# A change to a kernel

A Trainium2 kernel in raw Bass. Each change is traced through the code before it is run; then its result is given, and at the end why.

## The inputs

From the reference program:

~~~python
D_MODEL = 1024
BATCH = 1
SEQ = 256
DEPTH = 2
F32 = jnp.float32
RMS_EPS = 1e-6
NEG = -1e30
N_ATTN_HEADS = 8
ATTN_HEAD_DIM = 64
ATTN_WIDTH = N_ATTN_HEADS * ATTN_HEAD_DIM
REL_BUCKETS = 32
REL_MAX_DIST = 1024
SSD_HEADS = 24
SSD_HEAD_DIM = 64
SSD_INNER = SSD_HEADS * SSD_HEAD_DIM
SSD_GROUPS = 4
SSD_STATE = 128
SSD_CONV = 4
SSD_CHUNK = 128
SSD_XBC = SSD_INNER + 2 * SSD_GROUPS * SSD_STATE
SWA_KV_HEADS = 2
SWA_WINDOW = 128
SWA_BLOCK = 128
GDN_HEADS = 12
GDN_HEAD_DIM = 128
GDN_INNER = GDN_HEADS * GDN_HEAD_DIM
GDN_CONV = 4
GDN_CHUNK = 64
MOBA_BLOCK = 256
MOBA_TOPK = 3
MOBA_QBLOCK = 128
FFN_DIM = 2816
FFN_CONV = 3
MIX_WIDTH = SSD_INNER + ATTN_WIDTH
AB_SIZES = (SSD_INNER, SSD_XBC, SSD_HEADS, ATTN_WIDTH, SWA_KV_HEADS * ATTN_HEAD_DIM, SWA_KV_HEADS * ATTN_HEAD_DIM)
AB_COLS = sum(AB_SIZES)
AB_SPLITS = tuple(int(v) for v in np.cumsum(AB_SIZES)[:-1])
CD_COLS = sum(CD_SIZES)
CD_SPLITS = tuple(int(v) for v in np.cumsum(CD_SIZES)[:-1])
~~~

The reference program's inputs, by name, type and shape:

~~~text
x: float32 [1, 256, 1024]
c: float32 [1, 1024]
rel_bias: float32 [32, 8]
norm_w: float32 [2, 4, 1024]
ada_w: float32 [2, 1024, 6144]
ada_b: float32 [2, 6144]
ab_w_in: float32 [1, 1024, 4888]
ab_w_out: float32 [1, 2048, 1024]
ssd_conv_w: float32 [1, 4, 2560]
ssd_conv_b: float32 [1, 2560]
ssd_dt_bias: float32 [1, 24]
ssd_a_log: float32 [1, 24]
ssd_d: float32 [1, 24]
ssd_norm_w: float32 [1, 1536]
swa_sinks: float32 [1, 8]
cd_w_in: float32 [1, 1024, 7704]
cd_w_out: float32 [1, 2048, 1024]
gdn_conv_w: float32 [1, 4, 4608]
gdn_dt_bias: float32 [1, 12]
gdn_a_log: float32 [1, 12]
gdn_norm_w: float32 [1, 128]
ffn_w_up: float32 [2, 1024, 5632]
ffn_conv_w: float32 [2, 3, 5632]
ffn_conv_b: float32 [2, 5632]
ffn_w_down: float32 [2, 2816, 1024]
~~~

## The kernel

This version passes the check below. Parts that the changes do not touch are left out, as marked.

~~~python
from contextlib import ExitStack
import numpy as np
import concourse.bass as bass
from concourse import mybir
F32 = mybir.dt.float32
F32R = mybir.dt.float32r
ACT = mybir.ActivationFunctionType
ALU = mybir.AluOpType
AX = mybir.AxisListType
ds = bass.ds
P = 128
D_MODEL, SEQ = 1024, 256
DT = D_MODEL // P
NB = SEQ // P
AH, AD = 8, 64
SSD_H, SSD_P, SSD_G = 24, 64, 4
HPG = SSD_H // SSD_G
GH, GD, GC = 12, 128, 64
# ... lines 19 to 30 left out
PARTS, UNITS = layout()
# ... lines 32 to 34 left out
ADA_GROUPS = [range(m, m + 4) for m in range(52, 72, 4)] + [range(m, m + 2) for m in range(72, ADA_UNITS, 2)]
ADA_SUMMED = range(4 * ADA_QUADS, ADA_UNITS)
ADA_MID = (*range(20, 24), *range(28, 32))
ADA_RINGS = {range(0, 16): 8, range(16, 36): 4, range(36, 52): 4, range(52, 72): 8, range(72, 80): 4, range(80, 92): 6, range(92, 96): 8}
PRM, PRM_COLS = {}, 0
for _name, _rows in (("c", 8), ("ada_b", 96), ("norm", 64), ("conv0_w", 80), ("conv0_b", 20), ("ssd_norm", 12),
                     ("conv1_w", 144), ("gdn_norm", 1), ("up_w", 264), ("up_b", 88)):
    PRM[_name] = PRM_COLS
    PRM_COLS += _rows
PRM_G = -(-PRM_COLS // P)
ROW = {"dt_bias0": 0, "a_log0": 24, "d": 48, "sinks": 72, "dt_bias1": 80, "a_log1": 92}
ROW_COLS = 104
# ... lines 47 to 53 stand in the diff
def constants():
    c = np.zeros((P, CST_COLS), np.float32)
    p, f = np.arange(P)[:, None], np.arange(P)[None, :]
    put = lambda name, v: c.__setitem__((slice(None), slice(CST[name], CST[name] + v.shape[1])), v)
    put("ident", np.eye(P))
    put("ident_wrap", np.eye(P)[:, :64])
    put("ones", np.ones((P, P)))
# ... lines 61 to 67 stand in the diff
    for lv in range(LEVELS):
        b = 1 << lv
        m = (s // (2 * b) == t // (2 * b)) & (s // b % 2 == 0) & (t // b % 2 == 1)
        c[:, CST["level"] + lv * GC:CST["level"] + (lv + 1) * GC] = m
    put("ident_chunk", s == t)
    put("pick", np.broadcast_to(np.arange(255) == 127, (P, 255)))
    put("eps", np.full((P, 1), EPS_COL))
    return c
def bucket_rows():
    starts = [0, 1, 2, 3, 4, 5, 6, 7, 8, 9, 10, 11, 12, 13, 14, 15, 16, 21, 27, 35, 46, 59, 77, 99, 128, 166, 216]
    r = np.zeros((33, 2, 384), np.float32)
    for v in range(2):
# ... lines 80 to 86 left out
def build(nc, w_dram, ada_dram, x_dram, prm_dram, row_dram, cst_dram, bucket_dram, rel_dram, scratch, out_dram):
    with ExitStack() as ctx:
        sem = lambda name: ctx.enter_context(nc.semaphore(name))
        cursor = [-(-nc.sbuf_base // 32) * 32]
        def sb(name, shape, dt=F32, at=None):
            size = int(np.prod(shape[1:])) * 4
            off = cursor[0] if at is None else at
            t = nc.alloc_sbuf_tensor_at(name, [P] + list(shape[1:]), dt, offset=off)
            if at is None:
                cursor[0] += -(-size // 32) * 32
            return t
# ... lines 98 to 101 left out
        KB = 1024
# ... lines 103 to 115 left out
        at_hi, at_lo = region(22 * KB), region(22 * KB)
        a_hi = sb("a_hi", [P, 22, SEQ], F32R, at=at_hi)
        a_lo = sb("a_lo", [P, 22, SEQ], F32R, at=at_lo)
        arena = region(78 * KB)
# ... lines 120 to 123 left out
        ada_ssd = sb("ada_ssd", [P, 4, 8, P], at=at_hi)
# ... lines 125 to 141 left out
        yv = sb("yv", [P, 2, SEQ], at=arena + 26 * KB)
        prod = sb("prod", [P, 2, SEQ], at=arena + 28 * KB)
        prm_rows = sb("prm_rows", [P, PRM_G, P], at=arena + 20 * KB)
        bucket = sb("bucket", [P, 2, 384], at=arena + 24 * KB)
        rel = sb("rel", [P, 8], at=arena + 20 * KB + PRM_G * 512)
        bias_vec = sb("bias_vec", [P, 2, 384], at=arena + 27 * KB)
        dt_rows = sb("dt_rows", [P, SEQ], at=arena + 60 * KB)
        v_rows = sb("v_rows", [P, SEQ], at=arena + 61 * KB)
        scores = sb("scores", [P, AH, 384], at=at_hi)
        probs_t = sb("probs_t", [P, 4, 384], at=at_hi + 12 * KB)
        att_q = sb("att_q", [P, 4, SEQ], at=at_lo)
# ... lines 153 to 159 stand in the diff
        h_in = sb("h_in", [P, 1536], at=arena + 52 * KB)
        xd = sb("xd", [P, 1536], at=arena + 58 * KB)
        lmat = sb("lmat", [P, 2, 4, P], at=arena + 64 * KB)
        mmat = sb("mmat", [P, 2, 4, P], at=arena + 68 * KB)
        cexp = sb("cexp", [P, 2, 4, P], at=arena + 72 * KB)
        y_ssd = sb("y_ssd", [P, ZT, SEQ], at=at_lo)
        y_sq = sb("y_sq", [P, 4, 3, SEQ], at=arena + 64 * KB)
        group_rms = sb("group_rms", [P, 256], at=arena + 76 * KB)
        group_inv = sb("group_inv", [P, 256], at=arena + 77 * KB)
        y_mix = sb("y_mix", [P, ZT, SEQ], at=arena)
        NS = NB * GH
# ... lines 171 to 176 left out
        inv = sb("inv", [P, NS, GC], at=at_hi + 12 * KB)
        step_y = sb("step_y", [P, NS, GC], at=at_hi)
# ... lines 179 to 181 left out
        q_sq = sb("q_sq", [P, 3, 2, SEQ], at=at_hi + 8 * KB)
        k_junk = sb("k_junk", [P, 4, GD], at=at_hi)
        resid = sb("resid", [P, 2, 2, 4, GD], at=at_hi)
        v_new = sb("v_new", [P, 2, 3, 4, GD], at=at_lo)
        o_tok = sb("o_tok", [P, NB, GH, GD], at=extra)
        o_sq = sb("o_sq", [P, 3, 4, GD], at=at_hi + 8 * KB)
        o_t = sb("o_t", [P, 3, 4, P], at=arena)
        PB = [ctx.enter_context(nc.psum_tensor(f"proj{i}", [P, 512], F32)) for i in range(4)]
        AB = [ctx.enter_context(nc.psum_tensor(f"acc{i}", [P, 512], F32)) for i in range(4)]
        BANKS = PB + AB
        ada_ps = AB[3]
        def C(name, a=0, n=None, p0=0, p1=P):
            n = n or 128
            return cst[p0:p1, CST[name] + a:CST[name] + a + n]
        EPS = cst[:, CST["eps"]:CST["eps"] + 1]
        acc = lambda k: AB[k // 2][:, (k % 2) * SEQ:(k % 2 + 1) * SEQ]
        y_bank = lambda a, b: AB[2 * b + a]
        tile_at = lambda k: 18 + k if k < 4 else k - 4
        in_landed = [sem(f"in_landed{i}") for i in range(5)]
        bias_vec_stored, hankel_landed, out_stored = sem("bias_vec_stored"), sem("hankel_landed"), sem("out_stored")
        w_landed = [sem(f"w_landed{i}") for i in range(4)]
        ada_landed = [sem(f"ada_landed{i}") for i in range(8)]
        w_rounded, w_split, w_used = sem("w_rounded"), sem("w_split"), sem("w_used")
        ada_rows_mm, ada_copied = sem("ada_rows_mm"), sem("ada_copied")
# ... lines 206 to 212 stand in the diff
        x_sq, x_part, x_root, x_diag, x_turned, h_plain, h_scaled, h_rounded, h_ready = (
            sem(n) for n in ("x_sq", "x_part", "x_root", "x_diag", "x_turned", "h_plain", "h_scaled", "h_rounded", "h_ready"))
        z_silu = sem("z_silu")
        dt_read, conv_first, conv_taps, conv_done = (sem(n) for n in ("dt_read", "conv_first", "conv_taps", "conv_done"))
        copied = sem("copied")
        dt_copied, dt_turned, v0_copied, v0_turned = (sem(n) for n in ("dt_copied", "dt_turned", "v0_copied", "v0_turned"))
        up_first, up_taps, gelu_done, prod_done, g_rounded, g_ready = (
            sem(n) for n in ("up_first", "up_taps", "gelu_done", "prod_done", "g_rounded", "g_ready"))
        s_scored, s_biased, s_max, s_exp, s_norm = (sem(n) for n in ("s_scored", "s_biased", "s_max", "s_exp", "s_norm"))
        s_turned, s_copied, s_out, s_rounded, s_ready = (
            sem(n) for n in ("s_turned", "s_copied", "s_out", "s_rounded", "s_ready"))
        gate_abs, gate_exp, gate_ln, gate_ready = (sem(n) for n in ("gate_abs", "gate_exp", "gate_ln", "gate_ready"))
        d_item_mm, d_item, d_cum_mm, d_cum, d_tail, d_xd = (sem(n) for n in ("ssd_item_mm", "ssd_item", "ssd_cum_mm", "ssd_cum", "ssd_tail", "ssd_xd"))
        d_stepped = sem("ssd_stepped")
        d_decay_mm, d_diff, d_decay, d_mmat, d_y_mm, d_y = (
            sem(n) for n in ("ssd_decay_mm", "ssd_diff", "ssd_decay", "ssd_mmat", "ssd_y_mm", "ssd_y"))
        d_gated, d_sq, d_sum, d_root, d_inv, d_spread, d_mix, d_rounded, mix_ready = (
            sem(n) for n in ("ssd_gated", "ssd_sq", "ssd_sum", "ssd_root", "ssd_inv", "ssd_spread", "ssd_mix", "ssd_rounded", "mix_ready"))
        q_sqd, q_summed, q_read, k_sqd, k_root, k_scaled = (
            sem(n) for n in ("q_sqd", "q_summed", "q_read", "k_sqd", "k_root", "k_scaled"))
        v_turned, v_copied, k_turned, k_copied = (sem(n) for n in ("v_turned", "v_copied", "k_turned", "k_copied"))
        g_cum_mm, g_cum, g_tail, g_tot = (sem(n) for n in ("gdn_cum_mm", "gdn_cum", "gdn_tail", "gdn_total"))
        g_decay_mm, g_diff, g_decay, g_gram_mm, g_gram = (
            sem(n) for n in ("gdn_decay_mm", "gdn_diff", "gdn_decay", "gdn_gram_mm", "gdn_gram"))
        i_off, i_y_mm, i_y, i_z_mm, i_zt_mm, i_inv = (
            sem(n) for n in ("inv_off", "inv_y_mm", "inv_y", "inv_z_mm", "inv_zt_mm", "inv_done"))
        g_scaled = sem("gdn_scaled")
        c_ks_mm, c_resid, c_tr_mm, c_vnew, c_o_mm, c_o, c_u_mm, c_state = (
            sem(n) for n in ("scan_ks_mm", "scan_resid", "scan_tr_mm", "scan_vnew", "scan_o_mm", "scan_o", "scan_u_mm", "scan_state"))
        o_ms = sem("o_ms")
        zeroed, resid_zeroed = sem("zeroed"), sem("resid_zeroed")
        o_sqd, o_root, o_scaled, o_turned, o_mixed, o_rounded = (
            sem(n) for n in ("o_sqd", "o_root", "o_scaled", "o_turned", "o_mixed", "o_rounded"))
        o_split = sem("o_split")
        freed = {}
        totals = {}
        for name, (n0, cnt) in PARTS.items():
            key = {"dt": (dt_read, 1), "conv": (conv_taps, 3), "up": (up_taps, 2)}.get(name[:-1], (copied, 1))
# ... lines 251 to 262 left out
        before = {n: max((m for m in freed if m < n and bank_id(m) == bank_id(n)), default=None) for n in freed}
# ... lines 264 to 281 left out
            size = ADA_RINGS[units_]
            ring = ada_long if size == 8 else ada_out1 if size == 6 else ada_ssd if units_[0] == 36 else ada_mid if m in ADA_MID else ada_first
            return ring[:, m % size:m % size + count], size
        quad_rows = lambda i: (PB[2 - i % 2] if i < 4 else PB[3] if i > 6 else PB[2] if i == 5 else AB[3])[:, P * (i % 2 + 1):P * (i % 2 + 2)]
        ada_buffer = lambda p: (ada_pairs if 72 <= ADA_GROUPS[p][0] < 92 else ada_sum)[:, p % 2]
        ada_group = lambda m: next(p for p, q in enumerate(ADA_GROUPS) if m in q)
        names = {}
        def S(name, a=0, n=48, p0=0, p1=P):
            names.setdefault(name, len(names))
            assert len(names) <= 34
            return small[p0:p1, names[name], a:a + n]
        NORM_AT = {"y_ms": 0, "y_part": 4, "y_rms": 6, "y_inv": 8, "x_ms": 10, "x_rms": 12, "x_inv": 14, "root_table": 16, "x_part": 17}
# ... lines 294 to 299 stand in the diff
        O_BANK = (AB[3], PB[2])
        Y_BANK = (AB[2], AB[3], PB[2])
        POSTS = ("out0", "down0", "out1", "down1")
        G_BANKS = ((PB[0], PB[1]), (PB[1], PB[3]), (PB[0], PB[3]), (PB[1], PB[3]))
        G_ROWS = (g_low, g_low, g_high, g_low)
        ADA_BANK = {"down0": PB[0], "q1": PB[3], "k1": PB[3],
                    "v1": PB[3], "out1": PB[1], "down1": PB[2]}
        ADA_AFTER = {("down0", 20): 68, ("q1", 3): 72,
                     ("k1", 1): 74, ("k1", 3): 76, ("v1", 1): 78, ("down1", 3): 92, ("down1", 4): 94}
        for k in (5, 7, 9, 11, 13, 14):
            ADA_AFTER["out1", k] = 80 + k // 2 * 2 - 4
        ADA_AFTER["out1", 14] = 90
# ... lines 312 to 320 left out
        GRAM_BANK = (AB[0], AB[1], AB[3], PB[3], PB[0], PB[3])
        SCAN_O = (PB[1], AB[0], AB[1])
# ... lines 323 to 326 left out
        def _(sp):
            def load_w(n, i=0):
                if n >= 4:
                    sp.wait_ge(w_split, 8 * i + 2 * n - 6)
                sp.dma_start(raw[:, n % 4].rearrange("p (o a) b -> p o (a b)", o=1),
                             w_dram[:, ds(4 * i + n, 1), :]).then_inc(w_landed[n % 4], 16)
            def load_ada(m):
                slot, size = ada_slots(m)
                if 24 <= m < 36:
                    sp.wait_ge(ada_rows_mm, m // 4 - 1)
                elif any(m in q and m - size in q for q in ADA_RINGS) and not 16 <= m < 24:
                    if m - size in ADA_SUMMED:
                        sp.wait_ge(ada_terms, 8 * ada_group(m - size) + 8)
                    else:
                        sp.wait_ge(ada_rows_mm, (m - size) // 4 + 1)
                sp.dma_start(slot.rearrange("p o a b -> p o (a b)"), ada_dram[:, m:m + 1, :]).then_inc(ada_landed[m % 8], 16)
            def stream(n0, end):
                if end - n0 >= 4:
                    with sp.Fori(0, (end - n0) // 4) as i:
                        for j in range(4):
                            load_w(n0 + j, i)
                for n in range(n0 + (end - n0) // 4 * 4, end):
# ... lines 349 to 355 stand in the diff
                load_ada(m)
            sp.dma_start(x[:, :, :], x_dram).then_inc(in_landed[2], 16)
            for m in range(4, 8):
                load_ada(m)
            sp.dma_start(rows[:, :], row_dram.broadcast_to([P, ROW_COLS])).then_inc(in_landed[3], 16)
            sp.dma_start(bucket[0:33, :, :], bucket_dram).then_inc(in_landed[4], 16)
            sp.dma_start(rel[0:32, :], rel_dram).then_inc(in_landed[4], 16)
            for m in range(8, 16):
                load_ada(m)
            for n in range(4):
                load_w(n)
            sp.wait_ge(vec_copied, 1)
            sp.dma_start(scratch, bias_vec[0:AH, :, :]).then_inc(bias_vec_stored, 16)
            sp.wait_ge(bias_vec_stored, 16)
            hankel_load(0)
            n_q0, n_z0, n_out0, n_up0, n_down0, n_q1, n_out1, n_up1 = (
                PARTS[q][0] for q in ("q0", "z0", "out0", "up0", "down0", "q1", "out1", "up1"))
            stream(4, n_q0 + 2)
            for k in range(4):
                load_w(n_q0 + 2 + k)
# ... lines 376 to 382 stand in the diff
                load_w(n_z0 + 2 + k)
            stream(n_z0 + 6, n_z0 + 8)
            sp.wait_ge(s_ready, 4)
            for k in range(4):
                for m in range(36 + 4 * k, 40 + 4 * k):
                    load_ada(m)
                if k < 3:
                    stream(n_z0 + 8 + 2 * k, n_z0 + 10 + 2 * k)
            stream(n_z0 + 14, n_up0 + 4)
            for m in range(52, 60):
                load_ada(m)
# ... lines 394 to 402 left out
            sp.wait_ge(x_ready, 6)
# ... lines 404 to 415 left out
            sp.wait_ge(c_o, 12)
# ... lines 417 to 425 left out
            sp.wait_ge(ada_added, 92)
# ... lines 427 to 429 left out
            for q, (b, c) in enumerate(((0, slice(0, D_MODEL)), (1, slice(0, 512)), (1, slice(512, D_MODEL)))):
                sp.wait_ge(x_ready, 10 + q)
                sp.dma_start(out_dram[:, b, c], x[:, b, c]).then_inc(out_stored, 16)
            sp.wait_ge(out_stored, 48)
        @block.tensor
        def _(pe):
            def mm(out, a, b, start=True, stop=True):
                return pe.matmul(out, a, b, start=start, stop=stop, skip_group_check=True)
# ... lines 438 to 450 left out
            def ada_sums(m, bank):
                p = ada_group(m)
                pe.wait_ge(ada_terms, 8 * p + 8)
                for q in range(len(ADA_GROUPS[p])):
                    last = mm(bank[:, m + q:m + q + 1], ada_buffer(p)[:, q], C("ones", 0, 1))
# ... lines 456 to 478 left out
            def turn_dt(layer):
                bank = banks[PARTS[f"dt{layer}"][0]]
                pe.wait_ge(dt_copied, layer + 1)
                for b in range(NB):
                    last = mm(bank[:, SEQ + 24 * b:SEQ + 24 * b + 24], dt_rows[:, b * P:b * P + P], C("ident", 0, 24))
# ... lines 484 to 549 left out
            def spread_gain(post):
                layer, which = post // 2, 2 * (post % 2) + 1
                pe.wait_ge(gain_made, 4 * layer + which + 1)
                for k in range(DT):
                    last = mm(G_BANKS[post][k // 4][:, (k % 4) * P:(k % 4) * P + P], bc(gain[:, layer, which, k:k + 1], P, P), C("ident"))
# ... lines 555 to 562 left out
            def column_sums(out, tile, col, start, stop):
                for b in range(NB):
                    last = mm(out[:, 0:P], tile[:, b * P:b * P + P], C("pick", P - 1 - col - b), start and b == 0, stop)
                return last
            def spread_rows(out, cols):
                for b in range(NB):
                    last = mm(out[:, b * P:b * P + P], bc(cols[:, b:b + 1], P, P), C("ident"))
                return last
            def keep_busy(post, name, count):
                n = PARTS[name][0]
                pe.wait_ge(g_copied, 2 * post + 2)
                s, at, _ = freed[before[n]]
# ... lines 575 to 588 stand in the diff
                    pe.wait_ge(g_decay, 6)
                for h in range(AH):
                    p0, t = AD * (h % 2), h // 2
# ... lines 592 to 599 stand in the diff
                            last = pe.transpose(banks[PARTS["v0"][0]][:, SEQ + b * P:SEQ + b * P + P], v_rows[:, b * P:b * P + P], C("ident"))
                        last.then_inc(v0_turned, 1)
                if layer == 0:
                    for i in range(3):
                        ada_quad(4 + i)
                        if i:
                            ada_turn(3 + i)
                        project("z0", some=(i,))
                    ada_turn(6)
                else:
                    pe.wait_ge(s_biased, 32)
                    gram(0)
                    pe.wait_ge(q_read, 1)
                    gram(1)
                    project("z1", some=(0,))
                    pe.wait_ge(g_gram, 2)
                pe.wait_ge(copied, last_copy[f"v{layer}"])
                def values(t):
                    pe.wait_ge(s_copied, n8 + 2 * t + 2)
                    if t >= 2:
                        pe.wait_ge(s_ready, 4 * layer + t - 1)
                    for b, at, probs, first, end in ((0, 0, 2, True, True), (0, P, 0, True, False), (1, P, 1, False, True)):
                        for e in range(2):
# ... lines 623 to 629 stand in the diff
                    pe.wait_ge(s_norm, n8 + h + 1)
                    if h >= 3:
                        pe.wait_ge(s_copied, n8 + h - 2)
                    for b in range(3):
                        last = pe.transpose(AB[h % 3][:, b * P:b * P + P], scores[:, h, b * P:b * P + P], C("ident"))
                    last.then_inc(s_turned, 1)
                    if layer and h == 1:
                        pe.wait_ge(g_gram, 3)
                    if h in (2, 4, 6):
                        values(h // 2 - 1)
                    if layer and h == 1:
# ... lines 641 to 649 left out
                values(AH // 2 - 1)
# ... lines 651 to 664 left out
            def ssd():
                pe.wait_ge(conv_done, XBC_T)
                def item(m):
                    if m >= 4:
                        pe.wait_ge(d_item, m - 3)
                    return AB[m % 4]
                for m in range(7):
                    bank = item(m)
                    for q in range(4):
                        t, b = 4 * (m % 3) + q, m // 3
                        src = conv0[:, t, b * P:b * P + P] if m < 6 else conv0[:, 12 + q, 0:P]
                        last = pe.transpose(bank[:, q * P:q * P + P], src, C("ident"))
# ... lines 677 to 685 left out
                for b in range(NB):
                    mm(PB[2][:, 24 * b:24 * b + 24], C("triu"), S("da", 24 * b, 24))
                mm(PB[2][:, 48:72], C("ones"), S("da", 0, 24)).then_inc(d_cum_mm, 1)
# ... lines 689 to 695 left out
                def decay_rows(n):
# ... lines 697 to 699 left out
                    for q in range(4):
                        col = S("da", 24 * b + h0 + q, 1)
                        last = mm(AB[n % 2][:, q * P:q * P + P], bc(col, P, P), C("triu"))
# ... lines 703 to 717 left out
                def group_sums(g):
                    pe.wait_ge(d_sq, g + 1)
                    for k in range(3):
                        for q in range(4):
                            last = mm(PB[2][32 * q:32 * q + 32, 64 * g:64 * g + 64], C("ones", 0, 32), y_sq[:, g, k, 64 * q:64 * q + 64],
# ... lines 723 to 731 left out
                for half in range(2):
                    for q in range(4):
                        out = PB[half][:, :].rearrange("p (g t) -> p g t", g=2)[:, :, 64 * q:64 * q + 64]
                        last = mm(out, bc(C("ident", 32 * q, 1), P, P), group_inv[:, P * half:P * half + P].rearrange("p (g t) -> p g t", g=2))
                    last.then_inc(d_spread, 1)
                accumulate(0, (3,))
            def stacks(out, a, b, m):
                for q in range(8):
                    for j in range(2):
                        r = row_half(j)
                        last = mm(out[r, q * GC:q * GC + GC], a[r, 8 * m + q], b[r, 8 * m + q] if b is not None else C("ident_chunk", 0, GC, r.start, r.stop))
                return last
            def query_lengths(n):
                pe.wait_ge(q_sqd, n + 1)
                for e in range(2):
                    for b in range(NB):
                        col = 96 + b * GH + 2 * n + e
                        for j in range(2):
                            t = slice(b * P + (1 - j) * GC, b * P + (2 - j) * GC)
# ... lines 751 to 757 stand in the diff
                    pe.wait_ge(k_sqd, 4 * n - 12)
                for q in range(4):
                    b, h = (4 * n + q) // GH, (4 * n + q) % GH
                    last = pe.transpose(AB[n % 4][:, q * P:q * P + P], conv1[:, 12 + h, b * P:b * P + P], C("ident"))
                last.then_inc(k_turned, 1)
            def turn_values(n):
                if n < 4:
                    pe.wait_ge(k_copied, n + 3)
                    pe.wait_ge(k_sqd, 4 * n + 12)
                else:
                    pe.wait_ge(v_copied, n - 3)
                for q in range(4):
                    b, h = (4 * n + q) // GH, (4 * n + q) % GH
                    last = pe.transpose(AB[(n + 2) % 4][:, q * P:q * P + P], conv1[:, 24 + h, b * P:b * P + P], C("ident"))
                last.then_inc(v_turned, 1)
            def decay_sums():
                pe.wait_ge(gate_ready, 2)
                either = [bc(C("same_chunk", j * GC, 1), P, P) for j in range(2)]
                for q, summed in enumerate([C("triu_chunk"), C("same_chunk")] + either):
                    last = mm(PB[2][:, 24 * q:24 * q + 24], summed, S("da", 0, 24))
                last.then_inc(g_cum_mm, 1)
            def decays(n):
# ... lines 780 to 783 left out
                for q in range(4):
                    last = mm(AB[n % 4][:, q * P:q * P + P], bc(S("da", 4 * n + q, 1), P, P), C("triu_chunk"))
# ... lines 786 to 795 left out
            def gdn():
                pe.wait_ge(g_gram, 6)
                for lv in range(LEVELS):
# ... lines 799 to 807 left out
                    for m in range(3):
# ... lines 809 to 812 left out
                        if lv < LEVELS - 1:
                            stacks(BANKS[3 + m], inv_t, step_y, m).then_inc(i_z_mm, 1)
                        stacks(BANKS[m], step_y, inv_t, m).then_inc(i_zt_mm, 1)
                pe.wait_ge(i_inv, 3 * LEVELS)
# ... lines 817 to 864 left out
                pe.wait_ge(copied, last_copy["z1"])
# ... lines 866 to 873 left out
                for n, (g, b) in enumerate(OUT_STEPS):
# ... lines 875 to 879 left out
                    for q in range(4):
                        last = mm(PB[1 + n % 3][:, q * P:q * P + P], o_tok[:, b, 4 * g + q], C("ident", GC, P))
# ... lines 882 to 885 left out
            for g in range(PRM_G):
                last = pe.transpose(PB[g // 4][:, (g % 4) * P:(g % 4 + 1) * P], prm_rows[:, g, :], C("ident"))
# ... lines 888 to 891 left out
                if i:
                    ada_turn(i - 1)
                if i == 1:
                    turn_x(0, 0, range(4))
                    turn_x(0, 1, range(4))
            pe.wait_ge(in_landed[4], 32)
            pe.wait_ge(rel_ones, 1)
            for v in range(2):
                last = mm(PB[2 * v][0:AH, 0:384], rel[0:33, :], bucket[0:33, v, :])
            last.then_inc(vec_mm, 1)
            ada_turn(3)
# ... lines 903 to 909 stand in the diff
            project("v0")
            attention(0)
            ssd()
            accumulate(0, range(4, MIX_T))
            keep_busy(0, "up0", 5)
            turn_x(1, 0, range(4))
            turn_x(1, 1, (0, 1))
            project_first(PARTS["up0"][0], 1)
            project("up0", done=1)
            accumulate(1, range(FT))
            keep_busy(1, "dt1", 5)
            turn_x(2, 0, range(4))
# ... lines 922 to 928 stand in the diff
                if k < 2:
                    turn_keys(2 * k)
                    turn_keys(2 * k + 1)
                if k == 1:
                    decay_sums()
            for k in range(4):
                project("k1", some=(k,))
                if k == 0:
                    turn_keys(4)
                    turn_keys(5)
                if k == 2:
# ... lines 940 to 962 left out
        def _(act):
# ... lines 964 to 968 left out
            def ada_copy(i):
# ... lines 970 to 972 left out
                act.activation(ada_rows[:, i % 2], quad_rows(i), ACT.Copy).then_inc(ada_copied, 1)
            def round_half(n, a, i=0):
# ... lines 975 to 980 left out
                hi, _, src = w_half(n, a)
                act.activation(hi, src, ACT.Copy).then_inc(w_rounded, 1)
# ... lines 983 to 1009 left out
            def conv(layer):
                dst, base = convs[layer], layer * XBC_T
                cnt = (XBC_T, GQ_T)[layer]
                def first(k, i, j, ps):
                    w = prm[:, ds(PRM[f"conv{layer}_w"] + 3 * cnt + k, 1)]
                    b = prm[:, ds(PRM["conv0_b"] + k, 1)] if layer == 0 else 0.0
                    act.activation(dst[:, ds(k, 1), :], one(ps), ACT.Identity, bias=b, scale=w).then_inc(conv_first, 1)
# ... lines 1017 to 1020 left out
                stream(f"conv{layer}", first, silu)
            def up(layer):
                base = 2 * FT * layer
                def first(k, i, j, ps):
# ... lines 1025 to 1028 left out
                    act.activation((yv if half else yg)[:, s], ps, ACT.Identity, bias=b, scale=w).then_inc(up_first, 1)
                def finish(k, i, j):
# ... lines 1031 to 1035 left out
                    else:
                        act.wait_ge(prod_done, FT * layer + pair + 1)
                        act.nop(nofuse=True)
                        act.activation(a_hi[:, ds(pair, 1), :], prod[:, s:s + 1], ACT.Copy).then_inc(g_rounded, 1)
                stream(f"up{layer}", first, finish)
            def copy_unit(fn, dst):
                return lambda k, i, j, ps: act.activation(dst(k), ps, fn).then_inc(copied, 1)
            def gain_rows(post):
                act.wait_ge(g_spread, post + 1)
                for a in range(2):
                    act.activation(G_ROWS[post][:, a], G_BANKS[post][a][:, :], ACT.Copy).then_inc(g_copied, 1)
                act.activation(M("root_table", 0, 1), EPS, ACT.Sqrt)
            def post_norm(post):
                end = 2 * sum(PARTS[POSTS[post]])
                def square(a, b):
                    act.activation(y_junk[:, b, a], y_bank(a, b)[:, :], ACT.Square, scale=D_MODEL ** -0.5,
# ... lines 1052 to 1056 left out
                act.wait_ge(w_used, end - 1)
# ... lines 1058 to 1066 left out
            def mean_squares(norm):
                for b in range(NB):
# ... lines 1069 to 1073 left out
                    act.activation(x_junk[:, b, 0:w], x[:, b, 0:w], ACT.Square, scale=D_MODEL ** -0.5, accum_out=M("x_ms", b, 1)).then_inc(x_sq, 1)
# ... lines 1075 to 1078 left out
            def pre_norm(norm, first_unit):
# ... lines 1080 to 1088 left out
                for k in range(DT):
# ... lines 1090 to 1092 left out
                    if m % 2 == 0:
                        act.activation(h_hi[:, k], acc(k), ACT.Identity, bias=shift, scale=g).then_inc(h_rounded, 1)
                        act.activation(yr[:, k], acc(k), ACT.Identity, bias=shift, scale=g).then_inc(h_plain, 1)
                    else:
                        act.wait_ge(h_scaled, 4 * norm + k // 4 * 2 + k % 2 + 1)
                        act.activation(h_hi[:, k], yr[:, k], ACT.Copy).then_inc(h_rounded, 1)
# ... lines 1099 to 1101 left out
            def attention(layer):
                n8 = AH * layer
                act.wait_ge(s_max, layer + 1)
                for h in range(AH):
                    if layer and h == 4:
                        stream("v1", some=(3,))
                        act.wait_ge(w_used, 2 * (PARTS["v1"][0] + 4))
                        for b in range(NB):
                            act.activation(att_v[:, b], V_BANK[b][:, :], ACT.Copy).then_inc(copied, 2)
# ... lines 1111 to 1127 left out
                for h in range(AH):
# ... lines 1129 to 1131 left out
                    act.activation(probs_t[:, h % 4], AB[h % 3][:, 0:384], ACT.Copy).then_inc(s_copied, 1)
# ... lines 1133 to 1141 left out
            def attention_out(layer, t):
                act.wait_ge(s_out, AH * layer + 2 * t + 2)
                act.activation(a_hi[:, 18 + t], O_BANK[t % 2][:, 0:SEQ], ACT.Copy).then_inc(s_rounded, 1)
            def gates(layer):
# ... lines 1146 to 1148 left out
                act.activation(S("e", 0, n), S("abs", 0, n), ACT.Exp, scale=-1.0).then_inc(gate_exp, 1)
                act.activation(S("a", 0, heads), rows[:, ROW[f"a_log{layer}"]:ROW[f"a_log{layer}"] + heads], ACT.Exp).then_inc(gate_exp, 1)
                act.activation(S("be", 0, 24), S("bx", 0, 24), ACT.Exp, scale=-1.0).then_inc(gate_exp, 1)
                act.wait_ge(gate_ln, layer + 1)
                act.activation(S("ln", 0, n), S("u", 0, n), ACT.Ln).then_inc(gate_exp, 1)
            def copy_z(k, i, j, ps):
                act.activation(zs[:, k], ps, ACT.Copy).then_inc(copied, 1)
            def z_to_silu(k, i, j, ps):
                act.activation(zs1[:, k], ps, ACT.Silu).then_inc(copied, 1)
            def silu_z():
                act.wait_ge(copied, last_copy["z0"])
                for g in range(4):
                    act.activation(zs[:, 3 * g:3 * g + 3], zs[:, 3 * g:3 * g + 3], ACT.Silu).then_inc(z_silu, 1)
            def ssd():
                flat = lambda ap: ap.rearrange("p a b -> p (a b)")
                def item(m, dst, width=512):
                    act.wait_ge(d_item_mm, m + 1)
                    act.activation(dst, AB[m % 4][:, 0:width], ACT.Copy).then_inc(d_item, 1)
# ... lines 1167 to 1178 left out
                for n in range(12):
                    act.wait_ge(d_diff, n + 1)
                    if n >= 6:
                        act.wait_ge(d_y_mm, n - 1)
                        act.activation(flat(cexp[:, n % 2]), AB[n % 2][:, :], ACT.Exp)
# ... lines 1184 to 1196 left out
                act.activation(group_rms[:, :], PB[2][:, 0:256], ACT.Sqrt, bias=EPS, scale=1.0 / 384).then_inc(d_root, 1)
                for g in range(SSD_G):
                    stream("out0", some=(2 + g,))
                    act.wait_ge(d_mix, g + 1)
                    act.activation(a_hi[:, 3 * g:3 * g + 3], y_mix[:, 3 * g:3 * g + 3], ACT.Copy).then_inc(d_rounded, 1)
# ... lines 1202 to 1205 left out
            def key_squares(n):
# ... lines 1207 to 1209 left out
                for q in range(4):
                    act.activation(k_junk[:, q], AB[n % 4][:, q * P:q * P + P], ACT.Square,
# ... lines 1212 to 1220 left out
            def decays(n):
                flat = lambda ap: ap.rearrange("p a b -> p (a b)")
                act.wait_ge(g_diff, n + 1)
                act.activation(flat(egc[:, 4 * n:4 * n + 4]), AB[n % 4][:, :], ACT.Exp)
                d_ = flat(dec[:, 4 * n:4 * n + 4])
                act.activation(d_, d_, ACT.Exp).then_inc(g_decay, 1)
            def gdn():
                flat = lambda ap: ap.rearrange("p a b -> p (a b)")
                for lv in range(1, LEVELS):
                    for m in range(3):
                        s8 = slice(8 * m, 8 * m + 8)
                        act.wait_ge(i_y_mm, 3 * lv + m + 1)
                        act.activation(flat(step_y[:, s8]), BANKS[m][:, :], ACT.Copy).then_inc(i_y, 1)
                        if 3 * (lv - 1) + m + 4 < ZT:
                            stream("z1", z_to_silu, some=(3 * (lv - 1) + m + 4,))
                for n, (c, g) in enumerate(SCAN):
# ... lines 1237 to 1243 left out
                    act.activation(o_tok[r, b, 4 * g:4 * g + 4], bank[r, :].rearrange("p (a d) -> p a d", a=4),
                                   ACT.Copy).then_inc(c_o, 1)
# ... lines 1246 to 1248 left out
                for n, (g, b) in enumerate(OUT_STEPS):
# ... lines 1250 to 1252 left out
                    act.activation(a_hi[:, 4 * g:4 * g + 4, b * P:b * P + P], o_t[:, n % 3], ACT.Copy).then_inc(o_rounded, 1)
            def key0(k, i, j, ps):
                for kv in range(2):
                    for half in range(2):
                        last = act.activation(att_k[half * AD:half * AD + AD, kv], ps[kv * AD:kv * AD + AD], ACT.Copy)
                last.then_inc(copied, 1)
            def values(k, i, j, ps):
                act.activation(v_rows[:, :], ps, ACT.Copy).then_inc(v0_copied, 1)
            def turned_values():
                act.wait_ge(v0_turned, 1)
                act.activation(att_v[:, :, 0:P], banks[PARTS["v0"][0]][:, SEQ:2 * SEQ].rearrange("p (b c) -> p b c", b=NB),
                               ACT.Copy).then_inc(copied, 1)
# ... lines 1265 to 1277 stand in the diff
                    stream("k0", key0)
                else:
                    act.wait_ge(conv_done, XBC_T + GQ_T)
                    keys = copy_unit(ACT.Copy, lambda k: att_k[:, k])
                    for k in range(4):
                        stream("q1", query, some=(k,))
                        if k == 0:
                            gates(1)
                        if k < 2:
                            key_squares(2 * k)
                            key_squares(2 * k + 1)
                        elif k == 3:
                            tails()
# ... lines 1291 to 1335 left out
        def _(dve):
# ... lines 1337 to 1343 left out
            def split_half(n, a, i=0):
                if n >= UNITS:
                    return
                hi, lo, src = w_half(n, a)
                dve.wait_ge(w_rounded, 8 * i + 2 * n + a + 1)
                dve.tensor_tensor(lo, src, hi.bitcast(F32), ALU.subtract).then_inc(w_split, 1)
# ... lines 1350 to 1401 left out
            def taps(dst, w, ps, width, done, base, between):
                for s in range(1, width):
# ... lines 1404 to 1407 left out
                    dve.scalar_tensor_tensor(dst(slice(s, SEQ)), ps(slice(0, SEQ - s)), w(width - 1 - s), dst(slice(s, SEQ)),
# ... lines 1409 to 1420 left out
            def conv(layer):
                dst, base, cnt = convs[layer], layer * XBC_T, (XBC_T, GQ_T)[layer]
                def work(k, i, j, ps, halves):
                    dve.wait_ge(conv_first, base + k + 1)
                    taps(lambda t: dst[:, ds(k, 1), t], lambda tap: prm[:, ds(PRM[f"conv{layer}_w"] + tap * cnt + k, 1)],
                         lambda t: one(ps[:, t]), 4, conv_taps, 3 * (base + k), halves)
# ... lines 1427 to 1429 left out
            def up(layer):
                base = 2 * FT * layer
                def work(k, i, j, ps, halves):
# ... lines 1433 to 1436 left out
                    taps(lambda t: y[:, t], lambda tap: prm[:, ds(PRM["up_w"] + (3 * layer + tap) * 2 * FT + col, 1)],
                         lambda t: ps[:, t], 3, up_taps, 2 * (base + k), halves)
# ... lines 1439 to 1473 left out
            def post_norm(post):
                end = 2 * sum(PARTS[POSTS[post]])
# ... lines 1476 to 1485 left out
                dve.wait_ge(w_used, end - 1)
# ... lines 1487 to 1491 left out
                dve.wait_ge(w_used, end)
# ... lines 1493 to 1502 left out
            def unit_x(norm, b):
                dve.wait_ge(x_root, 2 * norm + b + 1)
                link(dve.reciprocal(M("x_inv", b, 1), M("x_rms", b, 1)))
                dve.tensor_scalar(diag[:, b], C("ident"), M("x_inv", b, 1), None, ALU.mult).then_inc(x_diag, 1)
# ... lines 1507 to 1516 left out
                def rest(k):
                    if k // 2 % 2 == 0:
                        dve.wait_ge(h_plain, 4 * norm + k // 4 * 2 + k % 2 + 1)
                    else:
                        dve.wait_ge(h_scaled, 4 * norm + k // 4 * 2 + k % 2 + 1)
                    dve.wait_ge(h_rounded, DT * norm + k + 1)
                    dve.tensor_tensor(h_lo[:, k], yr[:, k], h_hi[:, k].bitcast(F32), ALU.subtract).then_inc(h_ready, 1)
                for g in (0, 4):
                    plain(g + 2)
                    plain(g + 3)
                    for k in range(g, g + 4):
                        rest(k)
# ... lines 1529 to 1535 stand in the diff
                                             S("max", h, 1)).then_inc(s_biased, 1)
                    dve.tensor_tensor_reduce(scores[:, h, SEQ:384], AB[h % 3][:, SEQ:384], biases[layer][:, h, P:SEQ], 1.0, -3e38, ALU.add, ALU.max,
                                             S("max", 8 + h, 1)).then_inc(s_biased, 1)
                    if layer and h % 4 == 3:
                        dve.wait_ge(s_biased, 2 * (n8 + h + 1))
                        dve.tensor_scalar(heads(S("neg_max", 0, 16), h // 4), heads(S("max", 0, 16), h // 4), -1.0, None, ALU.mult).then_inc(s_max, 1)
                dve.wait_ge(s_biased, 2 * (n8 + AH))
                sink = bc(rows[:, ROW["sinks"]:ROW["sinks"] + 8].rearrange("p (a b) -> p a b", a=1), P, 2, 8)
                two = lambda t: S(t, 0, 16).rearrange("p (a b) -> p a b", a=2)
                if layer == 0:
                    link(dve.tensor_tensor(two("max"), two("max"), sink, ALU.max))
# ... lines 1547 to 1558 left out
                for h in range(AH):
# ... lines 1560 to 1598 left out
            def ssd():
# ... lines 1600 to 1618 left out
                def diff(n):
# ... lines 1620 to 1623 left out
                    for q in range(4):
                        last = dve.scalar_tensor_tensor(lmat[:, n % 2, q], AB[n % 2][:, q * P:q * P + P], S("cum", 24 * b + h0 + q, 1),
                                                        C("keep"), ALU.subtract, ALU.min)
# ... lines 1627 to 1690 left out
            def keys(n):
# ... lines 1692 to 1694 left out
                dve.tensor_tensor(k_tok[:, b, h:h + 4], AB[n % 4][:, :].rearrange("p (a d) -> p a d", a=4),
# ... lines 1696 to 1701 left out
            def value_tiles(n):
# ... lines 1703 to 1705 left out
                dve.tensor_tensor(v_tok[:, b, h:h + 4], AB[(n + 2) % 4][:, :].rearrange("p (a d) -> p a d", a=4),
                                  stack(S("k_len", 4 * n, 4), GD), ALU.mult).then_inc(v_copied, 1)
            def decays(n):
                keep = bc(C("keep_chunk", 0, GC).rearrange("p (a d) -> p a d", a=1), P, 4, GC)
                dve.wait_ge(g_decay_mm, n + 1)
                ps = AB[n % 4][:, :].rearrange("p (a d) -> p a d", a=4)
                for j in range(2):
                    r = slice(j * GC, j * GC + GC)
                    last = dve.tensor_tensor(dec[r, 4 * n:4 * n + 4], ps[r, :, r], stack(S("cum", 4 * n, 4, r.start, r.stop), GC), ALU.subtract)
                link(last)
                dve.tensor_tensor(dec[:, 4 * n:4 * n + 4], dec[:, 4 * n:4 * n + 4], keep, ALU.min).then_inc(g_diff, 1)
# ... lines 1717 to 1719 left out
            def off_blocks(lv, m):
                s8 = slice(8 * m, 8 * m + 8)
                mask = bc(C("level", lv * GC, GC).rearrange("p (a d) -> p a d", a=1), P, 8, GC)
                dve.tensor_tensor(off[:, s8], sys_t[:, s8], mask, ALU.mult).then_inc(i_off, 1)
            def systems(m):
                ident = bc(C("ident_chunk", 0, GC).rearrange("p (a d) -> p a d", a=1), P, 8, GC)
# ... lines 1726 to 1736 left out
            def gdn():
                ident = bc(C("ident_chunk", 0, GC).rearrange("p (a d) -> p a d", a=1), P, 8, GC)
                def scale_chunks(first, b):
                    t = conv1[:, first:first + GH, b * P:b * P + P]
                    dve.tensor_tensor(t, t, egc[:, b * GH:b * GH + GH], ALU.mult).then_inc(g_scaled, 1)
                for lv in range(LEVELS):
# ... lines 1743 to 1747 left out
                    if lv < LEVELS - 1:
# ... lines 1749 to 1751 left out
                    if lv:
                        for m in range(3):
                            s8 = slice(8 * m, 8 * m + 8)
                            dve.wait_ge(i_inv, 3 * (lv - 1) + m + 1)
                            if lv < LEVELS - 1:
# ... lines 1757 to 1762 left out
                        if lv < LEVELS - 1:
# ... lines 1764 to 1813 left out
                def scale(n):
# ... lines 1815 to 1822 left out
                dve.wait_ge(copied, last_copy["z1"])
                scale(0)
                scale(1)
                stream("out1", some=(0,))
                for n, (g, b) in enumerate(OUT_STEPS):
                    if n + 2 < len(OUT_STEPS):
                        scale(n + 2)
# ... lines 1830 to 1892 left out
            dve.wait_ge(vec_mm, 1)
            for v in range(2):
                last = dve.tensor_copy(bias_vec[0:AH, v], PB[2 * v][0:AH, 0:384])
            last.then_inc(vec_copied, 1)
# ... lines 1897 to 1917 left out
        def _(pool):
            pool.wait_ge(s_ready, 8)
            pool.memset(v_new[:, :, :, :, :], 0.0).then_inc(zeroed, 1)
            pool.wait_ge(i_zt_mm, 3 * (LEVELS - 1))
# ... lines 1922 to 1926 left out
def unit_columns(w, first, count, width=P):
    v = w[:, first:first + count * width].reshape(8, P, count, width)
# ... lines 1929 to 1931 left out
def unit_wide(w, first):
    return w[:, first:first + 512].reshape(4, 2, P, 512).transpose(2, 0, 1, 3).reshape(P, 4, 8 * P)
def kernel(**inputs):
# ... lines 1935 to 1966 left out
    scratch = nc.dram_tensor("bias_scratch", (AH, 2, 384), F32).ap()
# ... lines 1968 to 1972 left out
~~~

## The check

Each version is built for the chip and then run in the instruction-level simulator with its race detector on. The run must end, and the outputs must be finite and agree with the reference within bounds. A version can fail by a data race, a semaphore race, a deadlock, NaN or inf, wrong values, a read of memory that it has not written, or a refusal by the build. The simulator fills memory that was never written with NaN and refuses most reads of bytes that still belong to an earlier tile.

## Change 1, to the kernel above

~~~diff
--- before.py
+++ after.py
@@ -47,7 +47,7 @@
 LEVELS = 6
 CST, CST_COLS = {}, 0
 for _name, _n in (("ident", 128), ("ident_wrap", 64), ("ones", 128), ("triu", 128), ("triu_chunk", 128), ("same_chunk", 128),
-                  ("reverse", 128), ("keep", 128), ("keep_chunk", 64), ("level", LEVELS * 64),
+                  ("keep", 128), ("keep_chunk", 64), ("level", LEVELS * 64),
                   ("ident_chunk", 64), ("pick", 255), ("eps", 1)):
     CST[_name] = CST_COLS
     CST_COLS += _n
@@ -61,7 +61,6 @@
     put("triu", p <= f)
     put("triu_chunk", (p <= f) & (p // GC == f // GC))
     put("same_chunk", p // GC == f // GC)
-    put("reverse", p + f == P - 1)
     put("keep", np.where(f >= p, -NEG, NEG))
     s, t = p % GC, np.arange(GC)[None, :]
     put("keep_chunk", np.where(t >= s, -NEG, NEG))
@@ -153,7 +152,6 @@
         att_k = sb("att_k", [P, 4, SEQ], at=at_lo + 4 * KB)
         att_v = sb("att_v", [P, NB, 512], at=at_lo + 8 * KB)
         biases = (sb("bias0", [P, AH, SEQ], at=arena + 48 * KB), sb("bias1", [P, AH, SEQ], at=at_hi + 14 * KB))
-        hankels = (sb("hankel0", [P, AH, SEQ], at=arena + 20 * KB), sb("hankel1", [P, AH, SEQ], at=at_hi))
         xs_tok = sb("xs_tok", [P, NB, 1536], at=arena + 20 * KB)
         b_tok = sb("b_tok", [P, SSD_G, P], at=arena + 32 * KB)
         cb = sb("cb", [P, NB, SSD_G, P], at=arena + 48 * KB)
@@ -206,7 +204,7 @@
         ada_terms, ada_added, mods_read = sem("ada_terms"), sem("ada_added"), sem("mods_read")
         act_step, dve_step = sem("act_step"), sem("dve_step")
         rel_ones, prm_turned, prm_ready, c_ready = (sem(n) for n in ("rel_ones", "prm_turned", "prm_ready", "c_ready"))
-        vec_mm, vec_copied, hankel_mm, bias_ready = (sem(n) for n in ("vec_mm", "vec_copied", "hankel_mm", "bias_ready"))
+        vec_mm, vec_copied = sem("vec_mm"), sem("vec_copied")
         gain_made, g_spread, g_copied = (sem(n) for n in ("gain_made", "g_spread", "g_copied"))
         y_first, y_sqd, y_part, y_root, y_scaled, x_ready = (
             sem(n) for n in ("y_first", "y_sqd", "y_part", "y_root", "y_scaled", "x_ready"))
@@ -294,6 +292,8 @@
         M = lambda name, a, n: S("norm", NORM_AT[name] + a, n)
         def bc(ap, *shape):
             return ap.broadcast_to(list(shape))
+        def backwards(ap):
+            return ap[:, ::-1]
         def one(ap):
             return ap.rearrange("p (a t) -> p a t", a=1)
         last_copy = {q: freed[PARTS[q][0] + PARTS[q][1] - 1][1] for q in ("k0", "v0", "z0", "k1", "v1", "z1")}
@@ -349,7 +349,7 @@
                     load_w(n)
             def hankel_load(v):
                 src = bass.AP(tensor=scratch.tensor, offset=v * 384, ap=[[1, P], [768, AH], [1, SEQ]])
-                sp.dma_start(hankels[v][:, :, :], src).then_inc(hankel_landed, 16)
+                sp.dma_start(biases[v][:, :, :], src).then_inc(hankel_landed, 16)
             sp.dma_start(prm_rows[:, :, :], prm_dram).then_inc(in_landed[0], 16)
             sp.dma_start(cst[:, :], cst_dram).then_inc(in_landed[1], 16)
             for m in range(4):
@@ -376,7 +376,6 @@
                 load_ada(16 + k)
             load_w(n_z0)
             load_w(n_z0 + 1)
-            sp.wait_ge(hankel_mm, 1)
             for k in range(4):
                 for m in range(20 + 4 * k, 24 + 4 * k):
                     load_ada(m)
@@ -575,14 +574,8 @@
                 pe.wait_ge(s, at)
                 for _ in range(count):
                     mm(banks[n][:, :], C("ident"), cst[:, 0:512])
-            def bias_tiles(layer):
-                pe.wait_ge(hankel_landed, 16 * (layer + 1))
-                for q in range(4):
-                    last = mm(AB[q][:, :], C("reverse"), hankels[layer][:, 2 * q:2 * q + 2, :])
-                last.then_inc(hankel_mm, 1)
             def attention(layer):
                 n8 = AH * layer
-                pe.wait_ge(bias_ready, layer + 1)
                 pe.wait_ge(conv_taps, 3 * (XBC_T + layer * GQ_T))
                 pe.wait_ge(copied, last_copy[f"k{layer}"])
                 if layer:
@@ -592,8 +585,8 @@
                     q_, k_ = att_q[p0:p0 + AD, t], att_k[p0:p0 + AD, t if layer else h // 4]
                     if h >= 3:
                         pe.wait_ge(s_biased, 2 * (n8 + h - 2))
-                    mm(AB[h % 3][:, 0:SEQ], q_[:, P:2 * P], k_[:, 0:SEQ])
-                    mm(AB[h % 3][:, SEQ:SEQ + P], q_[:, 0:P], k_[:, 0:P]).then_inc(s_scored, 1)
+                    mm(AB[h % 3][:, 0:SEQ], backwards(q_[:, P:2 * P]), k_[:, 0:SEQ])
+                    mm(AB[h % 3][:, SEQ:SEQ + P], backwards(q_[:, 0:P]), k_[:, 0:P]).then_inc(s_scored, 1)
                     if layer == 0 and h == 2:
                         pe.wait_ge(v0_copied, 1)
                         for b in range(NB):
@@ -623,7 +616,7 @@
                             h = 2 * t + e
                             c0 = AD * (h if layer else h // 4)
                             last = mm(O_BANK[t % 2][AD * e:AD * e + AD, at:at + P], att_v[:, b, c0:c0 + AD],
-                                      probs_t[:, h % 4, probs * P:probs * P + P], first, end)
+                                      backwards(probs_t[:, h % 4, probs * P:probs * P + P]), first, end)
                             if b:
                                 last.then_inc(s_out, 1)
                 for h in range(AH):
@@ -751,7 +744,6 @@
                             last = mm(PB[3][row_half(j), col:col + 1], q_sq[:, n % 3, e, t], C("ones", 0, 1))
                 last.then_inc(q_summed, 1)
             def turn_keys(n):
-                pe.wait_ge(bias_ready, 2)
                 pe.wait_ge(conv_done, XBC_T + GQ_T)
                 if n >= 4:
                     pe.wait_ge(k_copied, n - 3)
@@ -903,7 +895,6 @@
             pe.wait_ge(vec_copied, 1)
             project_first(PARTS["dt0"][0], 0)
             project("conv0")
-            bias_tiles(0)
             pe.wait_ge(conv_taps, 3 * XBC_T)
             project("q0")
             project("k0")
@@ -922,7 +913,6 @@
             turn_x(2, 1, (0, 1))
             project_first(PARTS["dt1"][0], 2)
             project("conv1")
-            bias_tiles(1)
             pe.wait_ge(conv_taps, 3 * (XBC_T + GQ_T))
             for k in range(4):
                 project("q1", some=(k,))
@@ -1265,13 +1255,6 @@
             def mixer(layer):
                 stream(f"dt{layer}", lambda k, i, j, ps: act.activation(dt_rows[:, :], ps, ACT.Copy).then_inc(dt_copied, 1))
                 conv(layer)
-                for q in range(4):
-                    if q == 0:
-                        act.wait_ge(hankel_mm, layer + 1)
-                        if layer == 0:
-                            act.wait_ge(bias_vec_stored, 16)
-                    last = act.activation(biases[layer][:, 2 * q:2 * q + 2].rearrange("p a b -> p (a b)"), AB[q][:, :], ACT.Copy)
-                last.then_inc(bias_ready, 1)
                 query = lambda k, i, j, ps: act.activation(att_q[:, j], ps, ACT.Copy, scale=AD ** -0.5).then_inc(copied, 1)
                 if layer == 0:
                     stream("q0", query)
@@ -1529,7 +1512,7 @@
             def attention(layer):
                 n8 = AH * layer
                 heads = lambda ap, half: ap.rearrange("p (a b) -> p a b", a=2)[:, :, 4 * half:4 * half + 4]
-                dve.wait_ge(bias_ready, layer + 1)
+                dve.wait_ge(hankel_landed, 16 * (layer + 1))
                 for h in range(AH):
                     dve.wait_ge(s_scored, n8 + h + 1)
                     dve.tensor_tensor_reduce(scores[:, h, 0:SEQ], AB[h % 3][:, 0:SEQ], biases[layer][:, h], 1.0, -3e38, ALU.add, ALU.max,
~~~

### Trace

1. The hunks in order.
   - Constants table: `("reverse", 128)` goes, so `CST_COLS` falls by 128 and the offsets from `keep` onward shift.
   - `constants()`: `put("reverse", ...)` goes.
   - SBUF: `hankels` goes (arena+20 KB and at_hi).
   - Semaphores: `hankel_mm` and `bias_ready` go.
   - New helper `backwards(ap)` returns `ap[:, ::-1]`.
   - `hankel_load` now writes `biases[v]`.
   - SP loses `sp.wait_ge(hankel_mm, 1)` before ada units 20 and up.
   - PE loses `bias_tiles` (AB[0..3]) and the `bias_ready` waits in `attention` and `turn_keys`.
   - PE score matmuls take the query operand reversed; `values` takes `probs_t` reversed.
   - ACT loses the four PSUM-to-bias copies and a `bias_vec_stored` wait.
   - DVE waits for `hankel_landed` instead of `bias_ready`.

2. Constants. `C(name, ...)` reads through `CST[name]`, so offsets follow. The printed raw index is `cst[:, 0:512]` in `keep_busy`, still inside the table. `C("ident", GC, P)` spans columns 64..191, ident plus ident_wrap, both before the removed entry. No printed line still names `reverse`. Closed.

3. Algebra of the bias. The DMA source has offset `v * 384` and `ap=[[1, P], [768, AH], [1, SEQ]]`, so tile row p, head h, column c holds vec[h, v, p + c]. The old matmul with `reverse` gave row p the value vec[127 - p + c]. The new tile is therefore the old one with its partitions reversed. Largest index: 127 + 255 = 382, below 384. `scratch` is stored whole from `bias_vec[0:AH, :, :]`, whose 2 x 384 columns both come from `tensor_copy`, so no unwritten byte is read.

4. Do the scores match? `mm(out, a, b)` gives a.T @ b, with `a` stationary. With `backwards(q_[:, P:2 * P])`, output row p belongs to query 255 - p; with `backwards(q_[:, 0:P])`, to query 127 - p. Row p's bias vec[p + c] is the old bias of row 127 - p. The first add uses all 256 bias columns, the second `P:SEQ`; each block is reversed inside its own 128 rows, and the columns (keys) are untouched. The pairing holds for h = 0, 3 and 7, as the row order does not depend on h.

5. Does the reversal reach the output? Maxima, the sinks (broadcast over partitions) and the exponentials are per row. The transpose puts rows into columns: `probs_t` column j is query 127 - j of its block. In `values`, `probs_t` is the moving operand. Reversing each 128 columns makes output column j query j, for `(0, 0, 2)`, `(0, P, 0)` and `(1, P, 1)` alike. Output columns `at:at + P` are in natural order. The printed lines use the query order in no other place. Closed for values.

6. Is the reversed operand legal? Partitions stay in dim 0 with a row step; dim 1 steps -1, an element step along the partition. The Trainium skill's tensor engine page gives fast weight load a column range from -1,023 to 1,024 but excludes FP32 from that mode, so it does not decide this. Its SBUF page describes an operand as a start address and step/count pairs, which can express -1. The reversed start is the last 4-byte element, so it is aligned. Whether the slicing accepts `::-1` is builder behaviour and not printed; the page on access patterns shows no negative slice. This stays a residual risk of H.

7. Who orders the bias read? SP issues the load after `bias_vec_stored` reaches 16, so the scratch store has landed. DVE waits `hankel_landed` >= 16 for layer 0 and >= 32 for layer 1, before the first `tensor_tensor_reduce`. One DMA gives 16, so full counts are awaited. Could load 1 be in flight at the first wait? Its call site is in left-out lines. The old code put hankel1 at at_hi, where layer 0's a_hi lives, so it had to follow layer 0's work, long after DVE's first wait. No printed line contradicts that.

8. Does the earlier DMA into bias0 hit live bytes? bias0 is 8 x 256 x 4 = 8 KB, arena+48..56 KB. Formerly ACT wrote it after conv0; now SP writes it after `vec_copied`. Printed arena tenants: prm_rows, rel, bucket and bias_vec end at 30 KB; dt_rows and v_rows sit at 60..62 KB; cb at 48 KB and h_in at 52 KB come later, in `ssd()`. Ada rings: units 0..15 go through `ada_long`; their quads are issued on PE before `vec_mm`, and PE matmuls complete in program order, so `vec_copied` covers those reads. Units 16..31 already coexisted with a live bias0. The places of `yr`, `x_junk`, `diag` and `ada_long` are left out; an overlap of the first norm's scratch with 48..56 KB cannot be excluded.

9. bias1 is at_hi+14..22 KB. q_sq ends at 8 + 6 = 14 KB, k_junk is 0..2 KB, scores 0..12 KB. probs_t covers 12..18 KB and overlaps bias1, but ACT writes probs_t only after `s_norm`, behind all `s_biased` reads. `ada_ssd` covers at_hi+0..16 KB in layer 0, consumed there. a_hi fills all 22 KB, so the load must follow down0's matmuls. `x_ready` gains 3 per post (the final waits are 10, 11, 12), so `sp.wait_ge(x_ready, 6)` is the end of down0. The load's line itself is not printed.

10. Removed waits.
    - PE AB banks: attention's AB[0..2] and `turn_keys` AB[n % 4] follow `turn_x` users of `acc`. conv0 and conv1 projections need h, made from those reads, and `conv_taps` or `conv_done` is still awaited. AB[3] in `values` comes later still.
    - ACT's `bias_vec_stored` guarded xs_tok (arena+20..32 KB) against the store reading bias_vec at 27..30 KB. SP waits for the store before `hankel_load`, DVE waits for that load, and ACT waits `s_max`; the chain still holds.
    - SP's `hankel_mm` protected hankel0 against ada units 20..23. hankel0 no longer exists. prm_rows, rel and bucket were read before `vec_copied`, which SP awaited. The `load_w` waits on `w_split` through n_z0+1 also put SP well past conv0.
    - DVE no longer gets ACT's progress through `bias_ready`. It waits `s_scored`, and PE waits `copied` for the keys, an ACT increment after q0 and k0, so that order survives.
    - No printed waiter on `hankel_mm` or `bias_ready` remains, so no wait is starved.

11. Weighing. The row reversal is consistent from bias through scores to output, and each removed wait has a surviving chain. The riskiest new access is the early DMA into `biases[0]`, ordered for its reader by `dve.wait_ge(hankel_landed, 16 * (layer + 1))`. Against earlier tenants the printed lines show no overlap. Left over are a hidden tenant (B) and a negative step refused by the builder (H). The forecast is a pass.

Verdict before the run: it passes the check (chance of passing: 69 in 100).

### Result

The version was refused by the build.

~~~text
AssertionError: matmul: the stationary operand (lhsT) lowers to [[1024, 64], [-1, 128]], whose free dimension has a negative step; the compiler back end reads the stationary operand back to front, so lhsT cannot be reversed (the compiler back end: "RHS AP cannot have negative stride")
  line 433, in build: @block.tensor
  line 902, in _: attention(0)
  line 588, in attention: mm(AB[h % 3][:, 0:SEQ], backwards(q_[:, P:2 * P]), k_[:, 0:SEQ])
  line 436, in mm: return pe.matmul(out, a, b, start=start, stop=stop, skip_group_check=True)
~~~

## Trying a fix

The build stops at the first score matmul of `attention(0)`: its stationary operand lowers to `[[1024, 64], [-1, 128]]`, and the -1 is the free step that `backwards(q_[:, P:2 * P])` put there. Step 6 left legality open as a risk without knowing this rule. The next line, `backwards(q_[:, 0:P])`, has the same slip. In `values` the reversed `probs_t` is the moving operand, which the message does not name. A repair must still give score row p the query 127 - p of its block, with forward stationary reads. `query` fills `att_q` for both layers, so reading its PSUM source backwards stores query 255 - c in column c. Columns 0..127 then serve the block of queries 128..255, and columns 128..255 the first block. The direct bias load stays.

~~~diff
--- before.py
+++ after.py
@@ -586,6 +586,6 @@
                     if h >= 3:
                         pe.wait_ge(s_biased, 2 * (n8 + h - 2))
-                    mm(AB[h % 3][:, 0:SEQ], backwards(q_[:, P:2 * P]), k_[:, 0:SEQ])
-                    mm(AB[h % 3][:, SEQ:SEQ + P], backwards(q_[:, 0:P]), k_[:, 0:P]).then_inc(s_scored, 1)
+                    mm(AB[h % 3][:, 0:SEQ], q_[:, 0:P], k_[:, 0:SEQ])
+                    mm(AB[h % 3][:, SEQ:SEQ + P], q_[:, P:2 * P], k_[:, 0:P]).then_inc(s_scored, 1)
                     if layer == 0 and h == 2:
                         pe.wait_ge(v0_copied, 1)
@@ -1256,5 +1256,5 @@
                 stream(f"dt{layer}", lambda k, i, j, ps: act.activation(dt_rows[:, :], ps, ACT.Copy).then_inc(dt_copied, 1))
                 conv(layer)
-                query = lambda k, i, j, ps: act.activation(att_q[:, j], ps, ACT.Copy, scale=AD ** -0.5).then_inc(copied, 1)
+                query = lambda k, i, j, ps: act.activation(att_q[:, j], backwards(ps), ACT.Copy, scale=AD ** -0.5).then_inc(copied, 1)
                 if layer == 0:
                     stream("q0", query)
~~~

Both stationary operands now step forward, and row p still meets query 255 - p or 127 - p, so the bias pairing and the reversal in `values` hold. No byte, bank or count moves. New risks are an activation that refuses a negative step and a left-out reader of `att_q` in natural order. The refused build also hid the early write of `biases[0]` and the second bias load, whose neighbours are partly left out. A pass is more likely than not. Chance of passing: 77 in 100.

The patched version passed the check.

The run confirms that both score operands build with forward steps, that ACT may read `ps` backwards, and that the outputs agree; the patched version was not run on a chip. It cures the fault for the check and keeps the direct bias load, only moving the query reversal to ACT's read. The early write of `biases[0]` raised no complaint in this run. The printed lines show no further place to mend.

## Why change 1 failed

The deciding rule is the compiler back end's, which the builder enforces and gives in its message: the back end reads the stationary operand back to front, so a stationary operand may not step backwards in its free dimension. `mm(out, a, b)` makes the second argument that operand. Before the change both score matmuls passed plain slices of `q_`, and the order was put right on the bias side by `C("reverse")`, a matrix whose own columns were read forwards.

On a chip. The build refuses this version, so no program exists and nothing reaches a chip.

The trace in hindsight. Step 6 is where the trace went wrong. It put the right question, whether the reversed operand is legal, and step 4 had already noted that `a` is stationary. But step 6 took a start address and step/count pairs that "can express -1" as good evidence, and treated the encoding as if it were the rule of this operand.

It narrowed the remaining doubt to whether the slicing accepts `::-1`. The slice was accepted; the matmul refused the pattern it lowered to. Step 11 did name "a negative step refused by the builder (H)", which is what happened, but gave it too little weight and forecast a pass.

The code showed reversed operands in two roles: `backwards(q_[:, P:2 * P])` as the stationary one and the reversed `probs_t` as the moving one. Step 5 even called the second the moving operand, yet the two were never judged separately. The patched version still reverses the moving one and passes, so the role decides.

The row order of steps 3 to 5 is the one the patched version computes, and the accesses and waits weighed in steps 7 to 10 stand unchanged in it.

To carry over. When a change reverses a matmul operand, settle first whether it is the stationary or the moving one: a negative free step on lhsT is refused by the build, and the reversal can be made when the operand is written instead.
